# S5 state-space block with input norm, GLU gate, output projection and residual

A Trainium2 kernel in Tile, and a series of changes to it. Each change is traced through the code, then its result is given.

The kernel splits the fp32 operands of its projections into a high and a low F32R part and multiplies them on TensorE in three matmuls per pair, with the scan, gating and norms on VectorE and ScalarE. The gated output goes through a seven-product block scheme, `PRODUCTS = (3, 6, 1, 2, 4, 5, 7)`, whose weight sums `t_d` and activation sums `s_d` pass through DRAM scratch. Deferred work stands in the queues `front`, `back` and `side`, and each `step()` takes items from them between groups of matmuls. The `actp` tag has 64 slots, `act2` has 16, and the two PSUM tags alternate in groups of four banks. Semaphores are generated from the tile accesses, and a tile's slot is reused once the readers of the earlier tile are done.

## The inputs

The reference program's inputs, by name, type and shape:

~~~text
x: float32 [1, 1024, 2048]
pre_norm: float32 [1, 2048]
post_norm: float32 [1, 2048]
s5_w_in: float32 [1, 2048, 4096]
s5_a_re: float32 [1, 128, 64]
s5_a_im: float32 [1, 128, 64]
s5_log_dt: float32 [1, 128]
s5_b_re: float32 [1, 128, 64, 16]
s5_b_im: float32 [1, 128, 64, 16]
s5_c_re: float32 [1, 128, 16, 64]
s5_c_im: float32 [1, 128, 16, 64]
s5_d: float32 [1, 2048]
s5_w_glu: float32 [1, 2048, 2048]
s5_b_glu: float32 [1, 2048]
s5_w_out: float32 [1, 2048, 2048]
diff_w_in: float32 [0, 2048, 8192]
diff_lq1: float32 [0, 64]
diff_lk1: float32 [0, 64]
diff_lq2: float32 [0, 64]
diff_lk2: float32 [0, 64]
diff_subln: float32 [0, 128]
diff_w_out: float32 [0, 2048, 2048]
moba_w_in: float32 [0, 2048, 8192]
moba_w_out: float32 [0, 2048, 2048]
swa_w_in: float32 [0, 2048, 4608]
swa_sinks: float32 [0, 32]
swa_w_out: float32 [0, 2048, 2048]
~~~

## The kernel

This version passes the check below. Parts that the changes do not touch are left out, as marked.

~~~python
import math
from collections import deque
from contextlib import ExitStack
import concourse.bass as bass
import concourse.tile as tile
from concourse import mybir
from concourse._compat import with_exitstack
F32 = mybir.dt.float32
F32R = mybir.dt.float32r
I32 = mybir.dt.int32
AF = mybir.ActivationFunctionType
OP = mybir.AluOpType
AX = mybir.AxisListType
EPS = 1e-6
NS = 8
NK = 128
GC = 16
NP = 64
MAGIC = 1.5 * 2.0 ** 23
def _poly(op, v, out, z, coefs):
    op(v.tensor_scalar, out, z, coefs[0], coefs[1], op0=OP.mult, op1=OP.add)
    for c in coefs[2:]:
        op(v.tensor_tensor, out, out, z, op=OP.mult)
        op(v.tensor_scalar, out, out, c, None, op0=OP.add)
def _exp(op, v, pool, out, x, shape):
    xc = pool.tile(shape, F32, name="ex_x")
    n = pool.tile(shape, F32, name="ex_n")
    r = pool.tile(shape, F32, name="ex_r")
    p = pool.tile(shape, F32, name="ex_p")
    e = pool.tile(shape, I32, name="ex_e")
# ... lines 31 to 45 left out
def _rsqrt(nc, pool, dst, var, tag, n=1, k=1.0, meanwhile=None):
    v = nc.vector
    r = pool.tile([128, n], F32, name=tag + "_r")
    t = pool.tile([128, n], F32, name=tag + "_t")
    nc.scalar.activation(r, var, AF.Sqrt)
    if meanwhile is not None:
        meanwhile()
    v.reciprocal(r, r)
    v.tensor_tensor(t, r, r, op=OP.mult)
    v.tensor_tensor(t, t, var, op=OP.mult)
    v.tensor_scalar(t, t, -0.5 * k, 1.5 * k, op0=OP.mult, op1=OP.add)
    v.tensor_tensor(dst, r, t, op=OP.mult)
@with_exitstack
def s5_trunk_kernel(ctx: ExitStack, tc: tile.TileContext, x, pre_norm, post_norm, w_in, a_re, a_im,
# ... lines 60 to 62 left out
    D = x.shape[2]
    KT = D // 128
    G = D // GC
    HB = G // 4
# ... lines 67 to 69 left out
    consts = ctx.enter_context(tc.tile_pool(name="consts", bufs=1))
    actp = ctx.enter_context(tc.tile_pool(name="acts", bufs=4 * KT))
    wp = ctx.enter_context(tc.tile_pool(name="weights", bufs=3))
    ev = ctx.enter_context(tc.tile_pool(name="evac", bufs=3))
    ps = ctx.enter_context(tc.tile_pool(name="psum", bufs=4, space=bass.MemoryType.PSUM))
    dram = ctx.enter_context(tc.tile_pool(name="scratch", bufs=1, space=bass.MemoryType.DRAM))
    ctx.enter_context(tc.manual_schedule())
    def bank(tag):
        return ps.tile([128, 512], F32, tag=tag, name="ps_" + tag)
    assert KT == 16
    KH = KT // 2
    TERMS = {1: ((0, 0), (1, 1), OP.add), 2: ((0, 0),), 3: ((0, 1), (1, 1), OP.subtract),
             4: ((1, 0), (0, 0), OP.subtract), 5: ((1, 1),), 6: ((0, 0), (0, 1), OP.add),
             7: ((1, 0), (1, 1), OP.add)}
    PRODUCTS = (3, 6, 1, 2, 4, 5, 7)
# ... lines 85 to 98 left out
    def rows_cg(w, kt, c0, cols=512):
        n = w.shape[1]
        return bass.AP(tensor=w.tensor, offset=w.offset + kt * 128 * n + c0,
                       ap=[[n, GC], [GC * n, 8], [1, cols]])
    def quad(kt, nb, kh, nh):
        return rows_cg(w_out, KH * kh + kt, 1024 * nh + 512 * nb)
    def load_piece(i, ahead=False):
# ... lines 106 to 108 left out
        if kind == "out":
            nb, kt = b
            r = raw_t[i] = wp.tile([128, 512], F32, name="w_raw", bufs=4)
            nc.sync.dma_start(r, t_d[a][nb][kt] if a in t_d else quad(kt, nb, *TERMS[a][0]))
            return
        r = raw_t[i] = wp.tile([128, 512], F32, name="w_raw", bufs=4)
# ... lines 115 to 120 left out
    def split_piece(i):
        if i >= len(pieces) or i not in raw_t:
            return
        r = raw_t.pop(i)
        kind = pieces[i][0]
        if i >= last:
            h, l = actp.tile([128, 512], F32R, name="act"), actp.tile([128, 512], F32R, name="act")
        else:
            h, l = wp.tile([128, 512], F32R, name="w_hi"), wp.tile([128, 512], F32R, name="w_lo")
        if kind == "out":
            rv, hv, lv = r, h, l
        else:
            rv = r.rearrange("p (j g c) -> p j c g", j=4, c=GC)
            hv = h.rearrange("p (j c g) -> p j c g", j=4, c=GC)
            lv = l.rearrange("p (j c g) -> p j c g", j=4, c=GC)
        act.activation(hv, rv, AF.Copy)
        v.tensor_tensor(lv, rv, hv.bitcast(F32), op=OP.subtract)
        hi_t[i], lo_t[i] = h, l
    ident = consts.tile([128, 128], F32)
    kio = consts.tile([128, 128], F32)
    cmask = consts.tile([128, GC], F32)
    sgn = consts.tile([128, 1], F32)
    hpi = consts.tile([128, 1], F32)
# ... lines 144 to 154 left out
    gain = consts.tile([128, KT], F32)
    bhalf = consts.tile([128, KT], F32)
    dcol = consts.tile([128, HB], F32)
    tab2 = consts.tile([128, 3, G // 2], F32)
    tab_d = dram.tile([128, HB, 264], F32, name="tab_d")
    pw_d = dram.tile([8, G, 2, NP], F32, name="pw_d")
    bb_d = dram.tile([GC, G, 2, NP], F32, name="bb_d")
    u_d = [dram.tile([NS, GC, 8, NK], F32, name=f"u_d{t}") for t in range(KT)]
    g_d = [dram.tile([NS, GC, 8, NK], F32, name=f"g_d{t}") for t in range(KT)]
    z_d = [dram.tile([2, 128, 512], F32, name=f"z_d{t}") for t in range(KT)]
    y_d = [[dram.tile([128, 512], F32, name=f"y_d{h}_{k}") for k in range(KH)] for h in range(2)]
    s_d = {m: [dram.tile([128, 512], F32, name=f"s_d{m}_{k}") for k in range(KH)] for m in (1, 2, 4, 5, 6, 7)}
    t_d = {m: [[dram.tile([128, 512], F32, name=f"t_d{m}_{nb}_{kt}") for kt in range(KH)] for nb in range(2)]
           for m in (1, 3, 4, 6, 7)}
    NHP = 3
    hp_d = [dram.tile([128, 2, 128], F32, name=f"hp_d{i}") for i in range(NHP)]
    xk = x.rearrange("(k s) d -> s k d", s=NS)
    NQ = KT // 4
    p0 = ExitStack()
    keep = p0.enter_context(tc.tile_pool(name="keep", bufs=1))
    p0s = ExitStack()
    sm = p0s.enter_context(tc.tile_pool(name="small", bufs=1))
    ldt = sm.tile([G, 1], F32, name="ldt")
    lr = sm.tile([G, NP], F32, name="lr")
    li = sm.tile([G, NP], F32, name="li")
    gtmp = sm.tile([2 * KT, 128], F32, name="gtmp")
    dtmp = sm.tile([HB, 4, 32], F32, name="dtmp")
    rstd = sm.tile([128, NS], F32, name="rstd")
    var = sm.tile([128, NS], F32, name="var")
    ssq = sm.tile([128, NS, NQ], F32, name="ssq")
# ... lines 185 to 192 left out
    for s in range(4):
        for c in range(NQ):
            t = actp.tile([128, 512], F32, name="act")
# ... lines 196 to 203 left out
    for half in range(2):
        for kt in range(KT):
            hT[kt, half] = (actp.tile([128, 512], F32R, name="act"), actp.tile([128, 512], F32R, name="act"))
    p0x = ExitStack()
    xp = p0x.enter_context(tc.tile_pool(name="xload", bufs=4))
    def load_x(s):
        t = xp.tile([128, D], F32, name="x_t")
        nc.sync.dma_start(t, xk[s])
        for c in range(NQ):
            xa[s, c] = t[:, c * 512:(c + 1) * 512]
    sqa = ev.tile([128, 512], F32, name="ev_t", bufs=2)
    sqv = ev.tile([128, 512], F32, name="ev")
    dga = ev.tile([128, 512], F32, name="ev")
    def sq_x(s, c):
        if c % 2 == 0:
            act.activation(sqa, xa[s, c], AF.Square, accum_out=ssq[:, s, c:c + 1])
        else:
            v.scalar_tensor_tensor(sqv, xa[s, c], 1.0, xa[s, c], op0=OP.mult, op1=OP.mult,
                                   accum_out=ssq[:, s, c:c + 1])
    def rstd_x(s0, n):
        c = slice(s0, s0 + n)
        v.tensor_reduce(var[:, c], ssq[:, c], axis=AX.X, op=OP.add)
        v.tensor_scalar(var[:, c], var[:, c], 1.0 / D, EPS, op0=OP.mult, op1=OP.add)
        _rsqrt(nc, sm, rstd[:, c], var[:, c], "xr%d" % n, n)
    def diag_x(s):
        dg[s] = dga[:, 128 * s:128 * s + 128]
        v.tensor_scalar(dg[s], ident, rstd[:, s:s + 1], None, op0=OP.mult)
    def scale_x(s, c):
        if (s + c) % 2 == 0:
            act.activation(xa[s, c], xa[s, c], AF.Copy, scale=rstd[:, s:s + 1])
        else:
            v.tensor_scalar(xa[s, c], xa[s, c], rstd[:, s:s + 1], None, op0=OP.mult)
# ... lines 236 to 252 left out
    def chain(lst):
        def op(f, *a, **k):
            lst.append(lambda: f(*a, **k))
        return op
    gp = nc.gpsimd
    def small(name):
        return sm.tile([G, NP], F32, name=name)
    def merge(a, b):
        while a or b:
            for q in (a, b):
                if q:
                    ops.append(q.popleft())
# ... lines 265 to 269 left out
    dt = sm.tile([G, 1], F32, name="dt")
# ... lines 271 to 286 left out
    sn, cs = small("sn"), keep.tile([G, NP], F32, name="cs")
# ... lines 288 to 299 left out
    m_, am, cq, sq_ = small("m_"), small("am"), small("cq"), keep.tile([G, NP], F32, name="sq_")
# ... lines 301 to 311 left out
    pw = keep.tile([G, 9, 2, NP], F32, name="pw")
    pr, pi = pw[:, :, 0], pw[:, :, 1]
    ta = sm.tile([G, 4, NP], F32, name="ta")
    tb = sm.tile([G, 4, NP], F32, name="tb")
# ... lines 316 to 336 left out
    ch = keep.tile([G, 3, NP], F32, name="ch")
# ... lines 338 to 361 left out
    def params(n):
        for _ in range(n):
            if ops:
                ops.popleft()()
    def inv_den():
        v.reciprocal(den, den)
    def vec_gain():
        pb = bank("s")
        pe.transpose(pb[:, :2 * KT], gtmp, ident[:2 * KT, :2 * KT])
        v.tensor_copy(gain, pb[:, :KT])
    bperm = sm.tile([2 * KT, 128], F32, name="bperm")
    def vec_rest():
        pb = bank("s")
        pe.transpose(pb[:, :2 * KT], bperm, ident[:2 * KT, :2 * KT])
        v.tensor_scalar(bhalf, pb[:, KT:2 * KT], 0.5, None, op0=OP.mult)
        pb = bank("s")
        pe.transpose(pb[:, :HB], dtmp.rearrange("h j c -> h (j c)"), ident[:HB, :HB])
        v.tensor_copy(dcol, pb[:, :HB])
    x_done = []
    def prep():
# ... lines 382 to 386 left out
        big = p1.enter_context(tc.tile_pool(name="prep", bufs=1))
        craw = big.tile([G, GC, 2, NP], F32, name="tabA")
        brw = big.tile([G, 2, NP, GC], F32, name="tabB")
# ... lines 390 to 403 left out
        pst = big.tile([128, HB, 2, 4, 9], F32, name="st3")
# ... lines 405 to 416 left out
        def transposed(src, st, scale):
            o = st.rearrange("p h g c -> p c h g")
            for c0 in range(0, GC, 4):
                pb = bank("s")
                for j in range(4):
                    pe.transpose(pb[:, j * G:(j + 1) * G], src(c0 + j), ident[:G, :G])
                pv = pb[:, :4 * G].rearrange("p (c h g) -> p c h g", c=4, g=4)
                act.activation(o[:, c0:c0 + 4], pv, AF.Copy, scale=scale)
                yield pv, slice(c0, c0 + 4)
        for _ in range(YA):
            yield
        st = big.tile([128, HB, 2, 4, GC], F32, name="st12")
# ... lines 429 to 434 left out
        bb = big.tile([G, GC, 2, NP], F32, name="tabA")
# ... lines 436 to 438 left out
        for c0 in (0, 8):
            sl = slice(c0, c0 + 8)
            for o, a, b, op in ((0, 0, 1, OP.subtract), (1, 1, 0, OP.add)):
                t1 = ev.tile([128, 512], F32, name="ev_t", bufs=2).rearrange("g (c p) -> g c p", c=8)[:G]
                t2 = ev.tile([128, 512], F32, name="ev").rearrange("g (c p) -> g c p", c=8)[:G]
# ... lines 444 to 449 left out
        st = big.tile([128, HB, 4, GC], F32, name="st3")
# ... lines 451 to 455 left out
        zpad = ev.tile([128, 128], F32, name="ev_t", bufs=2)
# ... lines 457 to 465 left out
    def s5_begin():
        nonlocal s5
        s5 = s5s.enter_context(tc.tile_pool(name="s5", bufs=1))
        t = s5.tile([128, 4, NK], F32, name="S")
        v.memset(t, 0.0)
        S_b.append(t)
    C0 = math.sqrt(2.0 / math.pi)
    rot = [128, 2, 2, NK]
    def s5_steps(h):
        st = {}
        blk, o = divmod(h, 2)
        def tab():
            st["t"] = s5.tile([128, 264], F32, name="tab", bufs=2)
            nc.sync.dma_start(st["t"], tab_d[:, h])
        def tab_in():
            n = G * 2 * NP
            st["P"] = s5.tile([128, 4, 2, NP], F32, name="pw")
            st["B"] = s5.tile([128, 4, 2, NP], F32, name="bb")
            a = pw_d[0, 4 * h]
            nc.sync.dma_start(st["P"].rearrange("p g f n -> p (g f n)"),
                              bass.AP(tensor=a.tensor, offset=a.offset, ap=[[n, 8], [0, GC], [1, 512]]))
            a = bb_d[0, 4 * h]
            nc.sync.dma_start(st["B"].rearrange("p g f n -> p (g f n)"),
                              bass.AP(tensor=a.tensor, offset=a.offset, ap=[[0, 8], [n, GC], [1, 512]]))
        def out_coef(part):
            t = st["t"]
            def cf(i):
                return t[:, 192 + 36 * i:228 + 36 * i].rearrange("p (g t) -> p g t", g=4)[:, :, :, None] \
                    .to_broadcast([128, 4, 9, GC])
            def fld(f):
                return t[:, 64 * f:64 * f + 64].rearrange("p (g c) -> p g c", g=4)[:, :, None, :] \
                    .to_broadcast([128, 4, 9, GC])
            if part == 0:
                st["Q"] = s5.tile([128, 4, 9, GC], F32, name="Q", bufs=2)
                v.tensor_tensor(st["Q"], cf(0), fld(0), op=OP.mult)
            elif part == 1:
                st["tmp"] = s5.tile([128, 4, 9, GC], F32, name="otmp")
                v.tensor_tensor(st["tmp"], cf(1), fld(1), op=OP.mult)
            else:
                v.tensor_tensor(st["Q"], st["Q"], st["tmp"], op=OP.add)
        def in_coef(part):
            P, B = st["P"], st["B"]
            shp = [128, 4, 2, NP]
            if part == 0:
                st["wa"] = s5.tile(shp, F32, name="rotcb")
                v.tensor_tensor(st["wa"], P[:, :, 0:1].to_broadcast(shp), B, op=OP.mult)
            elif part == 1:
                st["wb"] = s5.tile(shp, F32, name="rotsb")
                v.tensor_tensor(st["wb"], P[:, :, 1:2].to_broadcast(shp), B, op=OP.mult)
            else:
                W = st["W1"] = s5.tile([128, 4, 2, NP], F32, name="W1", bufs=2)
                v.tensor_tensor(W[:, :, 0], st["wa"][:, :, 0], st["wb"][:, :, 1], op=OP.subtract)
                v.tensor_tensor(W[:, :, 1], st["wa"][:, :, 1], st["wb"][:, :, 0], op=OP.add)
        def phase(i):
            if i == 0:
                st["w"] = s5.tile([128, 2, NK], F32, name="ph_w")
                st["m"] = s5.tile([128, 2, NK], F32, name="ph_m")
            w, m = st["w"], st["m"]
            if i < 2:
# ... lines 525 to 527 left out
                v.tensor_scalar(m[:, i], m[:, i], -MAGIC, None, op0=OP.add)
                v.scalar_tensor_tensor(w[:, i], kio, f1, m[:, i], op0=OP.mult, op1=OP.subtract)
                v.scalar_tensor_tensor(w[:, i], kio, tab2[:, 2, q:q + 1], w[:, i], op0=OP.mult, op1=OP.add)
            else:
                v.tensor_scalar(m, w, -0.25, -0.25, op0=OP.is_lt, op1=OP.add)
                v.tensor_tensor(m, m, w, op=OP.add)
        def sincos():
            w, m = st["w"], st["m"]
            c = s5.tile([128, 2, NK], F32, name="cos", bufs=2)
            s = s5.tile([128, 2, NK], F32, name="sin", bufs=2)
            act.activation(w, w, AF.Abs)
            act.activation(m, m, AF.Abs)
            act.activation(c, w, AF.Sin, bias=hpi, scale=-2.0 * math.pi)
            act.activation(s, m, AF.Sin, bias=hpi, scale=-2.0 * math.pi)
            st["cb"] = c[:, None].to_broadcast(rot)
            st["sb"] = s[:, None].to_broadcast(rot)
        def build():
            pb = st["Hp"] = bank("s")
            for g in range(4):
                pe.matmul(pb[32 * g:32 * g + 32, :128], lhsT=st["t"][:, 128 + 16 * g:128 + 16 * g + 32],
                          rhs=st["Q"][:, g, :8].rearrange("p t c -> p (t c)"), start=True, stop=True,
                          tile_position=(0, 32 * g))
        def evac():
            hs = st["hs"] = s5.tile([128, 128], F32, name="H")
            act.activation(hs[:, GC:], st["Hp"][:, GC:128], AF.Copy)
            v.scalar_tensor_tensor(hs[:, :GC], cmask, dcol[:, h:h + 1], st["Hp"][:, :GC], op0=OP.mult, op1=OP.add)
            hp = hp_d[h % NHP]
            nc.gpsimd.dma_start(hp[:, 1], hs)
            t = st["T"] = s5.tile([128, 4, 128], F32, name="T", bufs=2)
            for g in range(4):
                a = hp[32 * g:32 * g + GC].rearrange("c a b -> c (a b)")
                nc.gpsimd.dma_start(t[:, g], bass.AP(tensor=a.tensor, offset=a.offset + 16,
                                                     ap=[[16, 8], [256, 16], [1, 128]]))
        def load_u():
            st["U"] = s5.tile([128, 4, NK], F32, name="U", bufs=2)
            nc.sync.dma_start(st["U"], u_d[blk].rearrange("s c g k -> (s c) g k")[:, 4 * o:4 * o + 4])
        def chunk_in():
            pb = bank("s")
            pv = st["pv"] = pb.rearrange("p (h i k) -> p h i k", h=2, i=2)
            for hh in range(2):
                for i in range(2):
                    for par in range(2):
                        pe.matmul(pv[64 * par:64 * par + 64, hh, i],
                                  lhsT=st["W1"][:, 2 * i + par, hh],
                                  rhs=st["U"][:, 2 * i + par], start=True, stop=True, tile_position=(0, 64 * par))
        def times(src, which):
            st["A" if which == "cb" else "B"] = s5.tile(rot, F32, name="rot" + which)
            v.tensor_tensor(st["A" if which == "cb" else "B"], st[src], st[which], op=OP.mult)
        def unrot():
            V = st["V"] = s5.tile(rot, F32, name="rotV")
            v.tensor_tensor(V[:, 0], st["A"][:, 0], st["B"][:, 1], op=OP.add)
            v.tensor_tensor(V[:, 1], st["A"][:, 1], st["B"][:, 0], op=OP.subtract)
        def scan():
            X = st["X"] = s5.tile(rot, F32, name="rotX")
            for i in range(2):
                r8 = tab2[:, 0, 2 * h + i:2 * h + i + 1].to_broadcast([128, NK])
                for hh in range(2):
                    v.tensor_tensor_scan(X[:, hh, i], r8, st["V"][:, hh, i], 0.0, op0=OP.mult, op1=OP.add)
        def state(par):
            S = S_b[0].rearrange("p (i a) k -> p a i k", a=2)
            n = NK - 1
            sl = slice(64 * par, 64 * par + 64)
            A, B = st["A"], st["B"]
            v.tensor_tensor(S[0:64, par, :, 1:], A[sl, 0, :, :n], B[sl, 1, :, :n], op=OP.subtract)
            v.tensor_tensor(S[64:128, par, :, 1:], A[sl, 1, :, :n], B[sl, 0, :, :n], op=OP.add)
        def output():
            pb = st["y"] = bank("s")
            py = pb.rearrange("p (g k) -> p g k", g=4)
            for g in range(4):
                pe.matmul(py[:, g], lhsT=st["T"][:, g], rhs=st["U"][:, g], start=True, stop=False)
                pe.matmul(py[:, g], lhsT=st["Q"][:, g, 1:].rearrange("p t c -> p (t c)"), rhs=S_b[0][:, g],
                          start=False, stop=True)
        def gelu(i):
            y = st["y"]
            if i == 0:
                t = st["gt"] = s5.tile([128, 512], F32, name="gel_t")
                act.activation(t, y, AF.Square)
                act.activation(t, t, AF.Copy, scale=C0 * 0.044715, bias=C0)
            elif i == 1:
                v.tensor_tensor(st["gt"], st["gt"], y, op=OP.mult)
            elif i == 2:
                act.activation(st["gt"], st["gt"], AF.Tanh)
            else:
                g = s5.tile([128, 512], F32, name="gel_g", bufs=2)
                v.scalar_tensor_tensor(g, st["gt"], 1.0, y, op0=OP.add, op1=OP.mult)
                nc.gpsimd.dma_start(g_d[blk].rearrange("s c g k -> (s c) g k")[:, 4 * o:4 * o + 4],
                                    g.rearrange("p (g k) -> p g k", g=4))
        return [(0, tab, ()), (1, tab_in, ()), (8, in_coef, (0,)), (9, in_coef, (1,)), (10, in_coef, (2,)),
                (12, phase, (0,)), (13, phase, (1,)), (14, phase, (2,)),
                (15, out_coef, (0,)), (16, out_coef, (1,)), (17, out_coef, (2,)), (18, sincos, ()),
# ... lines 618 to 621 left out
    TICK = 26
    thunks = {}
    def at(slot, f, *a):
        thunks.setdefault(slot, []).append((f, a))
    def plan(start):
        at(start, s5_begin)
        for h in range(HB):
            for off, f, a in s5_steps(h):
                at(start + TICK * h + off, f, *a)
    slot = [0]
    bg = [prep()]
    def advance(n):
        for _ in range(n):
            if bg[0] is not None and slot[0] >= BG0:
                if next(bg[0], 0) == 0:
                    bg[0] = None
                    plan(slot[0] + 14)
            for f, a in thunks.pop(slot[0], []):
                f(*a)
            slot[0] += 1
    def flush():
        while bg[0] is not None or thunks:
            advance(1)
    BG0, YA, YB = KT, 6, 7
    PI = [0]
    LA, SA = 4, 2
    def begin_piece():
        i = PI[0]
        PI[0] += 1
        load_piece(i + LA)
        split_piece(i + SA)
        return hi_t.pop(i), lo_t.pop(i)
    gact = {}
    to_fetch = deque((kt, half) for kt in range(KT) for half in range(2))
    fetched = deque()
    def fetch_g():
        if to_fetch:
            kt, half = to_fetch.popleft()
            r = act2.tile([128, 512], F32, name="act2")
            nc.sync.dma_start(r.rearrange("p (s k) -> p s k", s=4),
                              g_d[kt].rearrange("s c g k -> (c g) s k")[:, 4 * half:4 * half + 4])
            fetched.append((kt, half, r))
    def split(r, pool=None, name="act"):
        pool = pool or actp
        h, l = pool.tile([128, 512], F32R, name=name), pool.tile([128, 512], F32R, name=name)
        act.activation(h, r, AF.Copy)
        v.tensor_tensor(l, r, h.bitcast(F32), op=OP.subtract)
        return h, l
    def next_g():
        if fetched:
            kt, half, r = fetched.popleft()
            gact[kt, half] = split(r)
            fetch_g()
    pending = deque()
    evw = {}
    def evac_unit(t, h, p, i):
        if t < KT:
            o = ev.tile([128, 4, NK], F32, name="ev")
            act.activation(o[:, ::-1], p.rearrange("p (s k) -> p s k", s=4), AF.Copy)
            dst = u_d[t].rearrange("s c g k -> (c g) s k")[:, 4 * (1 - h):4 * (1 - h) + 4]
            nc.sync.dma_start(dst, o)
        elif i == 0:
            w = evw[h] = ev.tile([128, 512], F32, name="ev_t", bufs=2)
            act.activation(w, p, AF.Tanh, scale=0.5)
        else:
            o = ev.tile([128, 512], F32, name="ev")
            v.scalar_tensor_tensor(o, evw[h], 1.0, p, op0=OP.add, op1=OP.mult)
            (nc.sync if t < 2 * KT - 2 else nc.gpsimd).dma_start(z_d[t - KT][h], o)
    for s in range(2):
        for c in range(NQ):
# ... lines 692 to 696 left out
    NE = min(7, KT)
    pp0 = {0: bank("d")}
    first = [trans_x(0, k, None if k < 4 else bank("d"), (0, 1)) for k in range(NE)]
    for s in (2, 3):
        for c in range(NQ):
# ... lines 702 to 706 left out
        for k in range(NE):
            trans_x(0, k, first[k], (s,))
    split_piece(1)
    v.tensor_copy(bperm.rearrange("k (c g) -> k c g", c=GC), gtmp.rearrange("k (g c) -> k c g", c=GC))
    hooks = {}
    def hook(ui, kt, f, *a):
        hooks.setdefault((ui, kt), []).append((f, a))
    for i in range(4 * NQ):
        hook(0, i * KT // (4 * NQ), sq_x, 4 + i // NQ, i % NQ)
    params(3)
    hook(0, 4, inv_den)
    hook(0, 4, params, len(ops))
    hook(1, 2, vec_rest)
    hook(1, 0, rstd_x, 4, 4)
    for i in range(4 * NQ):
        hook(1, 1 + i * 5 * KT // (8 * 4 * NQ), scale_x, 4 + i % 4, i // 4)
    for k in range(4):
        hook(1, KT - 4 + k, trans_x, 1, k)
    xload = {0: (4,), 1: (5,), 2: (6,), 3: (7,)} if KT == 16 else {0: (4, 5, 6, 7)}
    for ui, (t, halves) in enumerate(units):
        pp = {h: bank("d") for h in halves} if ui else pp0
        lastz = ui == len(units) - 1
        for k0 in range(0, KT, 4):
            i = PI[0]
            wh, wl = begin_piece()
            for s in xload.get(i, ()):
                load_x(s)
            for j in range(4):
                kt = k0 + j
                js = slice(j * 128, (j + 1) * 128)
                tg = [(pp[h], hT[kt, h][0], hT[kt, h][1]) for h in halves]
# ... lines 738 to 745 left out
                if ui == 2:
                    trans_x(1, kt + 4)
                for f, a in hooks.get((ui, kt), ()):
                    f(*a)
                if ui == 2 and kt == KT - 1:
                    x_done.append(1)
                advance(len(halves))
                for _ in range(len(halves)):
                    if pending and pending[0][0] <= slot[0]:
                        evac_unit(*pending.popleft()[1])
                if lastz:
                    next_g()
        for i in range(1 if t < KT else 2):
            for h in pp:
                pending.append((slot[0] + 4 + 2 * i, (t, h, pp[h], i)))
        if KT < 16 or lastz:
            while pending:
                evac_unit(*pending.popleft()[1])
        if ui == len(units) - 2:
            flush()
            s5s.close()
            fin = ctx.enter_context(tc.tile_pool(name="fin", bufs=1))
            act2 = ctx.enter_context(tc.tile_pool(name="act2", bufs=KT))
            for _ in range(KT):
                fetch_g()
    ok = out.rearrange("(k s) d -> s k d", s=NS)
    front, back = deque(), deque()
    groups = [0]
    side = deque()
    def step():
        for _ in range(2 if len(front) > 4 else 1):
            if front:
                front.popleft()()
        for q in (back, side):
            if q:
                q.popleft()()
    def ahead(n, load, use, lag=2, queue=None):
        queue = back if queue is None else queue
        got = {}
        def item(i):
            if i < n:
                got[i] = load(i)
            if i >= lag:
                use(i - lag, got.pop(i - lag))
        for i in range(n + lag):
            queue.append(lambda i=i: item(i))
    def banks():
        groups[0] += 1
        return [bank("ds"[groups[0] % 2]) for _ in range(4)]
    def store(dst, t):
        nc.gpsimd.dma_start(dst, t)
    def fetch(src):
        r = ev.tile([128, 512], F32, name="ev")
        nc.sync.dma_start(r, src)
        return r
    S = {}
    def get_sum(m, kt):
        pool, name = (act2, "act2") if m in (3, 2, 7) else (actp, "act")
        h, l = pool.tile([128, 512], F32R, name=name), pool.tile([128, 512], F32R, name=name)
        nc.sync.dma_start(l.bitcast(F32), y_d[0][kt] if m == 3 else s_d[m][kt])
        return h, l
    def use_sum(m, kt, hl):
        h, l = hl
        act.activation(h, l.bitcast(F32), AF.Copy)
        v.tensor_tensor(l, l.bitcast(F32), h.bitcast(F32), op=OP.subtract)
        S[m][kt] = hl
    def fetch_sums(m):
        S[m] = {}
        ahead(KH, lambda kt: get_sum(m, kt), lambda kt, hl: use_sum(m, kt, hl))
    def weight_sums(i):
        kt, nb = i % KH, i // KH
        b = {}
        def load():
            for q in ((0, 0), (1, 1), (0, 1), (1, 0)):
                b[q] = act2.tile([128, 512], F32, name="act2")
                nc.sync.dma_start(b[q], quad(kt, nb, *q))
        def add(m, into):
            p, q, op = TERMS[m]
            t = act2.tile([128, 512], F32, name="act2") if into is None else b[into]
            v.tensor_tensor(t, b[p], b[q], op=op)
            store(t_d[m][nb][kt], t)
        return load, *(lambda m=m, q=q: add(m, q)
                       for m, q in ((1, None), (3, None), (7, (1, 1)), (4, (1, 0)), (6, (0, 1))))
    def glu_evac(m, pp):
        k = m % KH
        st = {}
        def gate(h):
            z = fin.tile([128, 512], F32, name="zl", bufs=2)
            nc.sync.dma_start(z, z_d[m][h])
            q = st[h] = ev.tile([128, 512], F32, name="ev_t", bufs=2)
            act.activation(q, pp[h], AF.Tanh, scale=0.25, bias=bhalf[:, m:m + 1])
            st["z"] = z
        def mix(h):
            q, z = st[h], st["z"]
            f = fin.tile([128, 512], F32, name="gf")
            gh, gl = gact[m, h]
            v.tensor_tensor(f, gh.bitcast(F32), gl.bitcast(F32), op=OP.add)
            v.scalar_tensor_tensor(q, q, 1.0, z, op0=OP.add, op1=OP.mult)
            v.tensor_tensor(q, q, f, op=OP.mult)
        def first():
            store(y_d[0][k], st[0])
            store(y_d[1][k], st[1])
            v.tensor_tensor(st[0], st[1], st[0], op=OP.subtract)
        def first_out():
            store(s_d[6][k], st[0])
        def recall():
            st["r"] = [fetch(y_d[h][k]) for h in range(2)]
        def second():
            store(s_d[4][k], st[1])
            r0, r1 = st["r"]
            t = st["t"] = ev.tile([128, 512], F32, name="ev")
            v.tensor_tensor(t, r0, st[1], op=OP.add)
            v.tensor_tensor(r0, r0, st[0], op=OP.add)
            v.tensor_tensor(r1, r1, st[1], op=OP.add)
            v.tensor_tensor(st[0], st[0], st[1], op=OP.subtract)
        def second_out():
            store(s_d[1][k], st["t"])
            store(s_d[5][k], st["r"][0])
            store(s_d[2][k], st["r"][1])
            store(s_d[7][k], st[0])
        steps = [lambda: gate(0), lambda: mix(0), lambda: gate(1), lambda: mix(1)]
        return steps + ([first, first_out] if m < KH else [recall, second, second_out])
    side.extend([lambda: None] * 12)
    plans = [weight_sums(i) for i in range(2 * KH)]
    side.append(plans[0][0])
    for i, p in enumerate(plans):
        side.append(plans[i + 1][0] if i + 1 < 2 * KH else lambda: None)
        side.extend(p[1:])
    for n in range(KT // 2):
        pp = banks()
        for k0 in range(0, KT, 2):
            if n == KT // 2 - 1 and k0 == 4:
                fetch_sums(3)
            wh, wl = begin_piece()
            for i in range(2):
                kt = k0 + i
                for j in range(2):
                    js = slice((2 * i + j) * 128, (2 * i + j + 1) * 128)
# ... lines 884 to 890 left out
                for _ in range(2):
                    next_g()
                step()
        for j in range(2):
            front.extend(glu_evac(2 * n + j, pp[2 * j:2 * j + 2]))
    Y = {}
    ysum = [fin.tile([128, 4, 4], F32, name=f"ysum{h}") for h in range(2)]
    yr = [fin.tile([128, 4], F32, name=f"yr{h}") for h in range(2)]
    pgain = []
    def y_tile(h, s, n):
        if (h, s, n) not in Y:
            Y[h, s, n] = actp.tile([128, 512], F32, name="act")
        return Y[h, s, n]
    def final(h, s, n):
        j = ev.tile([128, 512], F32, name="ev_t", bufs=2)
        act.activation(j, Y[h, s, n], AF.Square, accum_out=ysum[h][:, s, n:n + 1])
        gained.append((h, s, n))
    gained = deque()
    def gain_next():
        if gained and pgain:
            h, s, n = gained.popleft()
            v.tensor_tensor(Y[h, s, n], Y[h, s, n], pgain[n], op=OP.mult)
    def out_evac(m, nb, s, p):
        lo, hi = nb, 2 + nb
        if m == 3:
            act.activation(y_tile(0, s, hi), p, AF.Copy)
        elif m == 6:
            v.tensor_tensor(y_tile(1, s, hi), p, Y[0, s, hi], op=OP.add)
        elif m == 1:
            act.activation(y_tile(0, s, lo), p, AF.Copy)
            v.tensor_tensor(Y[1, s, hi], p, Y[1, s, hi], op=OP.add)
        elif m == 5:
            v.tensor_tensor(Y[0, s, lo], Y[0, s, lo], p, op=OP.subtract)
            v.tensor_tensor(Y[0, s, hi], p, Y[0, s, hi], op=OP.add)
            final(0, s, hi)
        elif m == 2:
            act.activation(y_tile(1, s, lo), p, AF.Copy)
            v.tensor_tensor(Y[1, s, hi], Y[1, s, hi], p, op=OP.subtract)
            final(1, s, hi)
        elif m == 4:
            v.tensor_tensor(Y[0, s, lo], p, Y[0, s, lo], op=OP.add)
            v.tensor_tensor(Y[1, s, lo], p, Y[1, s, lo], op=OP.add)
            final(1, s, lo)
        else:
            v.tensor_tensor(Y[0, s, lo], p, Y[0, s, lo], op=OP.add)
            final(0, s, lo)
    def out_scale(h):
        yv = fin.tile([128, 4], F32, name="yv")
        v.tensor_reduce(yv, ysum[h], axis=AX.X, op=OP.add)
        v.tensor_scalar(yv, yv, 1.0 / (64.0 * D), EPS, op0=OP.mult, op1=OP.add)
        _rsqrt(nc, fin, yr[h], yv, "yr", 4, 0.125)
    def out_x(h, s, n, pool):
        xr = ev.tile([128, 512], F32, name="ev") if pool is ev else pool.tile([128, 512], F32, name="act")
        nc.sync.dma_start(xr, xk[4 * h + s][:, n * 512:(n + 1) * 512])
        return xr
    def out_add(h, s, n, xr):
        v.scalar_tensor_tensor(Y[h, s, n], Y[h, s, n], yr[h][:, s:s + 1], xr, op0=OP.mult, op1=OP.add)
    def out_store(h, s, n, q):
        q.dma_start(ok[4 * h + s][:, n * 512:(n + 1) * 512], Y[h, s, n])
    def load_gain():
        for n in range(4):
            g = fin.tile([128, 512], F32, name=f"pgain{n}")
            nc.gpsimd.dma_start(g, bass.AP(tensor=post_norm.tensor, offset=post_norm.offset + 512 * n,
                                           ap=[[0, 128], [1, 512]]))
            pgain.append(g)
    def second_half(i, xr):
        s, n = i // 4, i % 4
        while any(g[0] == 1 and g[1] == s for g in gained):
            gain_next()
        out_add(1, s, n, xr)
        if i > 0:
            out_store(1, (i - 1) // 4, (i - 1) % 4, nc.gpsimd)
    xs = {}
    for q, m in enumerate(PRODUCTS):
        if q + 1 < len(PRODUCTS):
            nm = PRODUCTS[q + 1]
            fetch_sums(nm)
        if m == 2:
            load_gain()
        if m == 5:
            side.extend([lambda: None] * 5)
            side.append(lambda: out_scale(1))
            ahead(16, lambda i: out_x(1, i // 4, i % 4, ev), second_half, queue=side)
            side.append(lambda: out_store(1, 3, 3, nc.gpsimd))
        for nb in range(2):
            pp = banks()
            if m == 7 and nb == 1:
                break
            for kt in range(KH):
                wh, wl = begin_piece()
# ... lines 981 to 984 left out
                for s in range(4):
                    ss = slice(s * 128, (s + 1) * 128)
                    pe.matmul(pp[s], lhsT=yh[:, ss], rhs=wh, start=kt == 0, stop=False)
                    pe.matmul(pp[s], lhsT=yh[:, ss], rhs=wl, start=False, stop=False)
                    pe.matmul(pp[s], lhsT=yl[:, ss], rhs=wh, start=False, stop=kt == KH - 1)
                step()
                gain_next()
                if m == 7:
                    for j in (2 * kt, 2 * kt + 1):
                        xs[divmod(j, 4)] = out_x(0, *divmod(j, 4), actp)
            for s in range(4):
                front.append(lambda m=m, nb=nb, s=s, p=pp[s]: out_evac(m, nb, s, p))
    ws = []
    for s in range(4):
        ss = slice(s * 128, (s + 1) * 128)
        for kt in range(KH):
            if s == 0:
                split_piece(last + kt + min(2, KH - 1 - kt))
                ws.append((hi_t.pop(last + kt), lo_t.pop(last + kt)))
            wh, wl = ws[kt]
            yh, yl = S[7][kt]
            pe.matmul(pp[s], lhsT=yh[:, ss], rhs=wh, start=kt == 0, stop=False)
            pe.matmul(pp[s], lhsT=yh[:, ss], rhs=wl, start=False, stop=False)
            pe.matmul(pp[s], lhsT=yl[:, ss], rhs=wh, start=False, stop=kt == KH - 1)
            step()
            gain_next()
        if s == 0:
            while front:
                front.popleft()()
        while any(g[0] == 0 and g[1] == s for g in gained):
            gain_next()
        yv = fin.tile([128, 1], F32, name="yp", bufs=2)
        y1 = fin.tile([128, 1], F32, name="yq", bufs=2)
# ... lines 1018 to 1022 left out
        j = ev.tile([128, 512], F32, name="ev_t", bufs=2)
        act.activation(j, Ys, AF.Square, accum_out=y1)
        v.scalar_tensor_tensor(yv, y1, 1.0 / (64.0 * D), yv, op0=OP.mult, op1=OP.add)
        _rsqrt(nc, fin, yr[0][:, s:s + 1], yv, "yl", 1, 0.125,
               lambda: v.tensor_tensor(Ys, Ys, pgain[1], op=OP.mult))
        for n in (0, 2, 3, 1):
            out_add(0, s, n, xs[s, n])
            out_store(0, s, n, act)
    while back or side:
        step()
_INS = ['x', 'pre_norm', 'post_norm', 's5_w_in', 's5_a_re', 's5_a_im', 's5_log_dt', 's5_b_re', 's5_b_im',
        's5_c_re', 's5_c_im', 's5_d', 's5_w_glu', 's5_b_glu', 's5_w_out']
def kernel(**inputs):
    import numpy as np
    import concourse.bacc as bacc
    from concourse.bass_utils import run_bass_kernel_spmd
    nc = bacc.Bacc("TRN2", target_bir_lowering=False, num_devices=1)
    arrays, args = {}, []
    for name in _INS:
        a = np.ascontiguousarray(inputs[name])
        arrays[f"in_{name}_dram"] = a
        args.append(nc.dram_tensor(f"in_{name}_dram", a.shape, mybir.dt.from_np(a.dtype), kind="ExternalInput").ap())
    shape = tuple(inputs['x'].shape)
    args.append(nc.dram_tensor("out_0_dram", shape, F32, kind="ExternalOutput").ap())
    with tile.TileContext(nc) as tc:
        s5_trunk_kernel(tc, *args)
    r = run_bass_kernel_spmd(nc, [arrays], core_ids=[0])
    return r.results[0]["out_0_dram"]
~~~

## The check

Each version is built for the chip and then run in the instruction-level simulator with its race detector on. The run must end, and the outputs must be finite and agree with the reference within bounds. A version can fail by a data race (a PSUM bank conflict among them), a semaphore race, a deadlock, NaN or inf, wrong values, a read of memory that it has not written, or a refusal by the build. The simulator fills memory that was never written with NaN and refuses most reads of bytes that still belong to an earlier tile. Tile gives a tile its slot at its first write; tiles of one tag take their slots in the order in which the code first writes them, while other ready work may be reordered; a deadlock over slots is found when the kernel is built.

## Change 1, to the kernel above

~~~diff
--- before.py
+++ after.py
@@ -949,7 +949,7 @@
         q.dma_start(ok[4 * h + s][:, n * 512:(n + 1) * 512], Y[h, s, n])
     def load_gain():
         for n in range(4):
-            g = fin.tile([128, 512], F32, name=f"pgain{n}")
+            g = actp.tile([128, 512], F32, name="act")
             nc.gpsimd.dma_start(g, bass.AP(tensor=post_norm.tensor, offset=post_norm.offset + 512 * n,
                                            ap=[[0, 128], [1, 512]]))
             pgain.append(g)
@@ -964,14 +964,25 @@
     for q, m in enumerate(PRODUCTS):
         if q + 1 < len(PRODUCTS):
             nm = PRODUCTS[q + 1]
-            fetch_sums(nm)
-        if m == 2:
+            S[nm] = {}
+            def get(kt, nm=nm):
+                pool, name = (act2, "act2") if nm in (5, 7) else (actp, "act")
+                h, l = pool.tile([128, 512], F32R, name=name), pool.tile([128, 512], F32R, name=name)
+                nc.sync.dma_start(l.bitcast(F32), s_d[nm][kt])
+                return h, l
+            def use(kt, hl, nm=nm):
+                h, l = hl
+                act.activation(h, l.bitcast(F32), AF.Copy)
+                v.tensor_tensor(l, l.bitcast(F32), h.bitcast(F32), op=OP.subtract)
+                S[nm][kt] = hl
+            ahead(KH, get, use)
+        if m == 4:
             load_gain()
-        if m == 5:
-            side.extend([lambda: None] * 5)
-            side.append(lambda: out_scale(1))
-            ahead(16, lambda i: out_x(1, i // 4, i % 4, ev), second_half, queue=side)
-            side.append(lambda: out_store(1, 3, 3, nc.gpsimd))
+        if m == 7:
+            back.extend([lambda: None] * 4)
+            back.append(lambda: out_scale(1))
+            ahead(16, lambda i: out_x(1, i // 4, i % 4, ev), second_half)
+            back.append(lambda: out_store(1, 3, 3, nc.gpsimd))
         for nb in range(2):
             pp = banks()
             if m == 7 and nb == 1:
~~~

The change moves the pgain tiles to the actp "act" tag and loads them at product 4, fetches the sums of 5 rather than of 2 into act2, and runs the second-half tail from back during product 7. Two things are to be checked: whether every act2 tile written for S[7] gets a slot without waiting on later work, and whether actp holds Y, pgain, xs and the last weights together.

`PRODUCTS` is `(3, 6, 1, 2, 4, 5, 7)`, and the sums of each product after the first are fetched from `back` during the product before it. With `nm in (5, 7)` two neighbours share `act2`, whose `bufs=KT` gives 16 slots. Product 4's steps write S[5]: 8 pairs, 16 tiles. Each pair is read at `nb == 0` and again at `nb == 1`, so the first release follows the matmuls of `nb == 1`, kt 0. The first `get` for S[7] runs in the `step()` of product 5's `nb == 0`, kt 0, and its `nc.sync.dma_start(l.bitcast(F32), s_d[nm][kt])` needs a seventeenth slot.

Under `tc.manual_schedule()` the sync queue keeps the written order, and the Trainium skill's DMA page puts a wait on the issuing sequencer, before dispatch. With `LA` at 4, weights only up to kt 4 are queued ahead. The loads from kt 5 on stand behind the waiting DMA, so PE stops at kt 5, never reaches `nb == 1`, and frees no slot.

In `actp`, 32 Y, 4 pgain, 16 xs and 16 weight tiles make 68 against 64, less the Y[1] tiles already stored. That question belongs to product 7, behind the closed circle.

Verdict: it deadlocks.

Result: the version deadlocked.

~~~text
DeadlockException: Deadlock detected!
Tile act2_13233 (needed by I-13234, InstDMACopy from kernel.py::971) is waiting for a slot of tag 'act2' (without tag= or offset=, a tile's tag is its name) of pool 'act2' (bufs=16); all of that tag's slots are held by act2_12849, act2_12850, act2_12876, act2_12877, act2_12903, act2_12904, act2_12932, act2_12933, act2_12956, act2_12957, act2_12980, act2_12981, act2_13004, act2_13005, act2_13028, act2_13029.
If the tiles on a line above must be live at the same time, raise bufs= for their tag or give some of them another tag.
  line 1058, in kernel: with tile.TileContext(nc) as tc:
~~~

## Change 2, to the kernel above

~~~diff
--- before.py
+++ after.py
@@ -822,10 +822,15 @@
         def add(m, into):
             p, q, op = TERMS[m]
             t = act2.tile([128, 512], F32, name="act2") if into is None else b[into]
-            v.tensor_tensor(t, b[p], b[q], op=op)
+            nc.gpsimd.tensor_tensor(t, b[p], b[q], op=op)
             store(t_d[m][nb][kt], t)
-        return load, *(lambda m=m, q=q: add(m, q)
-                       for m, q in ((1, None), (3, None), (7, (1, 1)), (4, (1, 0)), (6, (0, 1))))
+        def first():
+            add(1, None)
+            add(3, None)
+        def second():
+            add(7, (1, 1))
+            add(4, (1, 0))
+        return load, first, second, lambda: add(6, (0, 1))
     def glu_evac(m, pp):
         k = m % KH
         st = {}
@@ -865,16 +870,23 @@
             store(s_d[7][k], st[0])
         steps = [lambda: gate(0), lambda: mix(0), lambda: gate(1), lambda: mix(1)]
         return steps + ([first, first_out] if m < KH else [recall, second, second_out])
-    side.extend([lambda: None] * 12)
+    for i in range(5):
+        side.append(lambda: None)
     plans = [weight_sums(i) for i in range(2 * KH)]
-    side.append(plans[0][0])
-    for i, p in enumerate(plans):
-        side.append(plans[i + 1][0] if i + 1 < 2 * KH else lambda: None)
-        side.extend(p[1:])
+    loads = deque(p[0] for p in plans)
+    for p in plans:
+        for j, f in enumerate(p[1:]):
+            def item(f=f, j=j):
+                if j == 0:
+                    for _ in range(2 if len(loads) == 2 * KH else 1):
+                        if loads:
+                            loads.popleft()()
+                f()
+            side.append(item)
     for n in range(KT // 2):
         pp = banks()
         for k0 in range(0, KT, 2):
-            if n == KT // 2 - 1 and k0 == 4:
+            if n == KT // 2 - 2 and k0 == 10:
                 fetch_sums(3)
             wh, wl = begin_piece()
             for i in range(2):
@@ -909,7 +921,7 @@
     def gain_next():
         if gained and pgain:
             h, s, n = gained.popleft()
-            v.tensor_tensor(Y[h, s, n], Y[h, s, n], pgain[n], op=OP.mult)
+            nc.gpsimd.tensor_tensor(Y[h, s, n], Y[h, s, n], pgain[n], op=OP.mult)
     def out_evac(m, nb, s, p):
         lo, hi = nb, 2 + nb
         if m == 3:
@@ -949,7 +961,7 @@
         q.dma_start(ok[4 * h + s][:, n * 512:(n + 1) * 512], Y[h, s, n])
     def load_gain():
         for n in range(4):
-            g = fin.tile([128, 512], F32, name=f"pgain{n}")
+            g = actp.tile([128, 512], F32, name="act")
             nc.gpsimd.dma_start(g, bass.AP(tensor=post_norm.tensor, offset=post_norm.offset + 512 * n,
                                            ap=[[0, 128], [1, 512]]))
             pgain.append(g)
@@ -964,14 +976,25 @@
     for q, m in enumerate(PRODUCTS):
         if q + 1 < len(PRODUCTS):
             nm = PRODUCTS[q + 1]
-            fetch_sums(nm)
-        if m == 2:
+            S[nm] = {}
+            def get(kt, nm=nm):
+                pool, name = (act2, "act2") if nm in (5, 7) else (actp, "act")
+                h, l = pool.tile([128, 512], F32R, name=name), pool.tile([128, 512], F32R, name=name)
+                nc.sync.dma_start(l.bitcast(F32), s_d[nm][kt])
+                return h, l
+            def use(kt, hl, nm=nm):
+                h, l = hl
+                act.activation(h, l.bitcast(F32), AF.Copy)
+                v.tensor_tensor(l, l.bitcast(F32), h.bitcast(F32), op=OP.subtract)
+                S[nm][kt] = hl
+            ahead(KH, get, use)
+        if m == 4:
             load_gain()
-        if m == 5:
-            side.extend([lambda: None] * 5)
-            side.append(lambda: out_scale(1))
-            ahead(16, lambda i: out_x(1, i // 4, i % 4, ev), second_half, queue=side)
-            side.append(lambda: out_store(1, 3, 3, nc.gpsimd))
+        if m == 7:
+            back.extend([lambda: None] * 4)
+            back.append(lambda: out_scale(1))
+            ahead(16, lambda i: out_x(1, i // 4, i % 4, ev), second_half)
+            back.append(lambda: out_store(1, 3, 3, nc.gpsimd))
         for nb in range(2):
             pp = banks()
             if m == 7 and nb == 1:
~~~

The change moves the weight sums and gain multiplies to GpSimd, regroups the side queue, fetches S[3] earlier, puts pgain in actp, re-pools the sums and moves the second-half tail to product 7. Two things are to be checked: whether act2 slots for weight_sums and S[3] are free when first written, and whether the S[7] tiles get act2 slots without waiting on later reads of S[5].

Before the weight sums start, 16 raw tiles of `fetch_g` fill `act2`; two `next_g()` calls per step drain them. The sixth step runs the first plan: 4 raw tiles remain, two loads add 8 and `first()` adds 2, making 14 of 16. Later plans hold at most 10. The 5 + 48 items of `side` end at step 52, counted from 0, while `n == KT // 2 - 2 and k0 == 10` is step 106. S[3] therefore finds 16 free slots.

S[5] and S[7] both go to `act2` through `nm in (5, 7)`. S[5], 16 tiles, is complete in product 4 and is read over both `nb` passes of product 5. S[7]'s first `get` runs in the first `step()` of product 5. Its DMA on `nc.sync` waits for S[5]'s first pair, which the matmuls of `nb == 1`, kt 0 release.

Those matmuls need weights that `load_piece` puts on the same queue. With `LA` at 4, only kt 0 to 4 of `nb == 0` were queued earlier. `tc.manual_schedule()` keeps the order, so the load for kt 5 stays behind the DMA, PE stops there, and no S[5] tile is released. The slot and the load wait on each other.

Verdict: it deadlocks.

Result: the version deadlocked.

~~~text
DeadlockException: Deadlock detected!
Tile act2_13233 (needed by I-13234, InstDMACopy from kernel.py::983) is waiting for a slot of tag 'act2' (without tag= or offset=, a tile's tag is its name) of pool 'act2' (bufs=16); all of that tag's slots are held by act2_12849, act2_12850, act2_12876, act2_12877, act2_12903, act2_12904, act2_12932, act2_12933, act2_12956, act2_12957, act2_12980, act2_12981, act2_13004, act2_13005, act2_13028, act2_13029.
If the tiles on a line above must be live at the same time, raise bufs= for their tag or give some of them another tag.
  line 1070, in kernel: with tile.TileContext(nc) as tc:
~~~

## Change 3, to the kernel above

~~~diff
--- before.py
+++ after.py
@@ -822,10 +822,15 @@
         def add(m, into):
             p, q, op = TERMS[m]
             t = act2.tile([128, 512], F32, name="act2") if into is None else b[into]
-            v.tensor_tensor(t, b[p], b[q], op=op)
+            nc.gpsimd.tensor_tensor(t, b[p], b[q], op=op)
             store(t_d[m][nb][kt], t)
-        return load, *(lambda m=m, q=q: add(m, q)
-                       for m, q in ((1, None), (3, None), (7, (1, 1)), (4, (1, 0)), (6, (0, 1))))
+        def first():
+            add(1, None)
+            add(3, None)
+        def second():
+            add(7, (1, 1))
+            add(4, (1, 0))
+        return load, first, second, lambda: add(6, (0, 1))
     def glu_evac(m, pp):
         k = m % KH
         st = {}
@@ -865,16 +870,23 @@
             store(s_d[7][k], st[0])
         steps = [lambda: gate(0), lambda: mix(0), lambda: gate(1), lambda: mix(1)]
         return steps + ([first, first_out] if m < KH else [recall, second, second_out])
-    side.extend([lambda: None] * 12)
+    for i in range(5):
+        side.append(lambda: None)
     plans = [weight_sums(i) for i in range(2 * KH)]
-    side.append(plans[0][0])
-    for i, p in enumerate(plans):
-        side.append(plans[i + 1][0] if i + 1 < 2 * KH else lambda: None)
-        side.extend(p[1:])
+    loads = deque(p[0] for p in plans)
+    for p in plans:
+        for j, f in enumerate(p[1:]):
+            def item(f=f, j=j):
+                if j == 0:
+                    for _ in range(2 if len(loads) == 2 * KH else 1):
+                        if loads:
+                            loads.popleft()()
+                f()
+            side.append(item)
     for n in range(KT // 2):
         pp = banks()
         for k0 in range(0, KT, 2):
-            if n == KT // 2 - 1 and k0 == 4:
+            if n == KT // 2 - 2 and k0 == 10:
                 fetch_sums(3)
             wh, wl = begin_piece()
             for i in range(2):
@@ -909,7 +921,7 @@
     def gain_next():
         if gained and pgain:
             h, s, n = gained.popleft()
-            v.tensor_tensor(Y[h, s, n], Y[h, s, n], pgain[n], op=OP.mult)
+            nc.gpsimd.tensor_tensor(Y[h, s, n], Y[h, s, n], pgain[n], op=OP.mult)
     def out_evac(m, nb, s, p):
         lo, hi = nb, 2 + nb
         if m == 3:
~~~

The change moves the weight-sum adds and the gain multiplies to GpSimd, packs each plan's five adds into three side items with loads one plan ahead, and calls fetch_sums(3) earlier. Two things are to be checked: whether the act2 tiles of fetch_g, weight_sums and S[3] fit the tag's KT slots in write order, and whether each in-place add leaves intact every b tile that a later add reads.

`act2` has 16 slots, all holding raw tiles of `fetch_g` when the GLU loop begins. Two `next_g()` calls precede each `step()`. Five empty items lead `side`, so the first plan runs at step 5, counted from 0, with 12 raw tiles split and 4 left. Two loads write 8 tiles and `first()` 2 more: 14. Each later plan adds at most one load, so current tiles, next tiles and sums make at most 4 + 4 + 2 = 10. The 5 + 16 * 3 = 53 items end at step 52. `fetch_sums(3)` is called at step 106, and its 16 tiles fit; its sources `y_d[0]` come from glu_evac of m below 8, whose stores run by n == 4.

Sums 1 and 3 write tiles of their own. Sum 7 overwrites `b[(1, 1)]`; the remaining sums read (1, 0), (0, 0) and (0, 1). Sum 4 overwrites `b[(1, 0)]`, and sum 6 reads only (0, 0) and (0, 1).

All operands lie in SBUF. The Trainium skill's GPSIMD page gives each core its own 16 partitions, so consecutive adds on one tile cross no core, and every slot wait is on earlier code.

Verdict: it passes the check.

Result: the version passed the check.

## Change 4, on top of change 3

~~~diff
--- before.py
+++ after.py
@@ -1000,15 +1000,15 @@
                     pe.matmul(pp[s], lhsT=yh[:, ss], rhs=wl, start=False, stop=False)
                     pe.matmul(pp[s], lhsT=yl[:, ss], rhs=wh, start=False, stop=kt == KH - 1)
                 step()
-                gain_next()
-                if m == 7:
-                    for j in (2 * kt, 2 * kt + 1):
-                        xs[divmod(j, 4)] = out_x(0, *divmod(j, 4), actp)
+                if m == 4 or m == 7:
+                    gain_next()
             for s in range(4):
                 front.append(lambda m=m, nb=nb, s=s, p=pp[s]: out_evac(m, nb, s, p))
     ws = []
     for s in range(4):
         ss = slice(s * 128, (s + 1) * 128)
+        for n in range(4):
+            xs[n] = out_x(0, s, n, actp)
         for kt in range(KH):
             if s == 0:
                 split_piece(last + kt + min(2, KH - 1 - kt))
@@ -1038,10 +1038,10 @@
         _rsqrt(nc, fin, yr[0][:, s:s + 1], yv, "yl", 1, 0.125,
                lambda: v.tensor_tensor(Ys, Ys, pgain[1], op=OP.mult))
         for n in (0, 2, 3, 1):
-            out_add(0, s, n, xs[s, n])
+            out_add(0, s, n, xs[n])
             out_store(0, s, n, act)
-    while back or side:
-        step()
+    while back:
+        back.popleft()()
 _INS = ['x', 'pre_norm', 'post_norm', 's5_w_in', 's5_a_re', 's5_a_im', 's5_log_dt', 's5_b_re', 's5_b_im',
         's5_c_re', 's5_c_im', 's5_d', 's5_w_glu', 's5_b_glu', 's5_w_out']
 def kernel(**inputs):
~~~

The change loads the residual tiles xs four at a time in the last loop, calls gain_next in the product loop only for products 4 and 7, and ends by draining back alone. Two things are to be checked: whether every Y tile is multiplied by its pgain on GpSimd before out_add reads it, and whether side holds no remaining item when the closing loop starts.

`final` puts (h, s, n) into `gained`: product 2 gives n 2 and 3 of half 1, product 4 n 0 and 1, product 5 n 2 and 3 of half 0, and product 7's `nb == 0` n 0. Product 4's last four finals run in product 5's first four steps, while the first `second_half` is the ninth side item. `second_half` calls `gain_next` until no (1, s) entry is left, then `out_add`. The last loop does the same for (0, s), with `front` emptied at `s == 0`. `pgain` is filled at product 2. The `break` queues no entry for n == 1 of half 0; the lambda multiplies `Ys` by `pgain[1]` on VectorE ahead of the four `out_add` calls. The tracked accesses to Y order GpSimd before VectorE.

The weight sums' 53 items leave `side` during the GLU loop's 128 steps. Product 5 appends 5 + 1 + 18 + 1 = 25. Products 5 and 7 take 16 + 8 steps, and the last loop's first step takes the twenty-fifth. `back` finished its 10 items in product 5.

In `actp`, 32 Y, 16 weight and 16 residual tiles total 64 of 64 slots, so no residual load waits on later work.

Verdict: it passes the check.

Result: the version passed the check.

## Change 5, to the kernel above

~~~diff
--- before.py
+++ after.py
@@ -988,15 +988,15 @@
                     pe.matmul(pp[s], lhsT=yh[:, ss], rhs=wl, start=False, stop=False)
                     pe.matmul(pp[s], lhsT=yl[:, ss], rhs=wh, start=False, stop=kt == KH - 1)
                 step()
-                gain_next()
-                if m == 7:
-                    for j in (2 * kt, 2 * kt + 1):
-                        xs[divmod(j, 4)] = out_x(0, *divmod(j, 4), actp)
+                if m == 4 or m == 7:
+                    gain_next()
             for s in range(4):
                 front.append(lambda m=m, nb=nb, s=s, p=pp[s]: out_evac(m, nb, s, p))
     ws = []
     for s in range(4):
         ss = slice(s * 128, (s + 1) * 128)
+        for n in range(4):
+            xs[n] = out_x(0, s, n, actp)
         for kt in range(KH):
             if s == 0:
                 split_piece(last + kt + min(2, KH - 1 - kt))
@@ -1026,10 +1026,10 @@
         _rsqrt(nc, fin, yr[0][:, s:s + 1], yv, "yl", 1, 0.125,
                lambda: v.tensor_tensor(Ys, Ys, pgain[1], op=OP.mult))
         for n in (0, 2, 3, 1):
-            out_add(0, s, n, xs[s, n])
+            out_add(0, s, n, xs[n])
             out_store(0, s, n, act)
-    while back or side:
-        step()
+    while back:
+        back.popleft()()
 _INS = ['x', 'pre_norm', 'post_norm', 's5_w_in', 's5_a_re', 's5_a_im', 's5_log_dt', 's5_b_re', 's5_b_im',
         's5_c_re', 's5_c_im', 's5_d', 's5_w_glu', 's5_b_glu', 's5_w_out']
 def kernel(**inputs):
~~~

The change fetches the residual tiles four per s inside the last loop, restricts the product loop's gain_next calls to products 4 and 7, and makes the closing loop drain only back. Two things are to be checked: whether side, with its second_half stores, is empty before the closing loop, and whether each Y tile has its pgain multiply ahead of its out_add.

The weight sums put 12 + 1 + 16 * 6 = 109 items into `side`, and the GLU loop makes 128 steps, so `side` is empty before the products. Product 5 appends 5 empty items, `out_scale(1)`, 18 items of `ahead` with lag 2, and one store: 25. Product 5 makes 16 steps and product 7's `nb == 0` makes 8. The first of the last loop's 32 steps takes the final store. The 10 items for S[7] leave `back` within product 5, so the closing loop has nothing to do.

Every `final` entry reaches `gained`, and the skipped calls only leave entries there. `second_half` runs `gain_next` until no (1, s) entry remains; all half-1 finals are done after product 5's fourth step, and its first use is the ninth side item. The last loop drains (0, s) likewise, after `front` is emptied at `s == 0`. For n == 1 of half 0 the `break` queues nothing, and the lambda multiplies `Ys` by `pgain[1]` ahead of the `out_add` calls.

`xs[n]` is read by its own s before it is rebound, and 32 Y, 16 weight and 16 residual tiles fit the 64 `actp` slots.

Verdict: it passes the check.

Result: the version passed the check.
